# A change to a kernel

A Trainium2 kernel in raw Bass. Each change is traced through the code before it is run; then its result is given, and at the end why.

## The inputs

From the reference program:

~~~python
D_MODEL = 1024
BATCH = 1
SEQ = 512
DEPTH = 2
CHUNK = 64
HEAD_DIM = 64
A_HEADS = 8
A_LEFT_CHUNKS = 8
A_BAND = (A_LEFT_CHUNKS + 1) * CHUNK
REL_CLIP = 128
A_WIDTH = A_HEADS * HEAD_DIM
B_HEADS = 8
B_KV_HEADS = 2
B_WINDOW = 128
B_LEFT_CHUNKS = B_WINDOW // CHUNK - 1
B_BAND = (B_LEFT_CHUNKS + 1) * CHUNK
B_WIDTH = B_HEADS * HEAD_DIM
B_KV_WIDTH = B_KV_HEADS * HEAD_DIM
N_BRANCHES = 2
IN_COLS = 3 * A_WIDTH + B_WIDTH + 2 * B_KV_WIDTH + N_BRANCHES * D_MODEL
D_FF = 2816
N_EXPERTS = 8
TOP_K = 2
D_FF_EXPERT = 1408
N_DENSE = (DEPTH + 1) // 2
N_MOE = DEPTH // 2
EPS = 1e-6
NEG_INF = -1e30
kernel_name = "hybrid_chunk_relpos_swa_sink_moe"
_drawn_inputs = setup_inputs
def setup_inputs(seed: int = 0) -> dict:
    key = jax.random.key(seed)
    ks = jax.random.split(key, 20)
    def nrm(k, shape, scale):
        return jax.random.normal(k, shape, jnp.float32) * scale
    return {
        "x": nrm(ks[0], (BATCH, SEQ, D_MODEL), 1.0),
        "norm_mix": 1.0 + nrm(ks[1], (DEPTH, D_MODEL), 0.05),
        "w_in": nrm(ks[2], (DEPTH, D_MODEL, IN_COLS), D_MODEL ** -0.5),
        "b_gate": nrm(ks[3], (DEPTH, N_BRANCHES * D_MODEL), 0.1),
        "rel_bias": nrm(ks[4], (DEPTH, A_HEADS, 2 * REL_CLIP + 1), 0.1),
        "sinks": nrm(ks[5], (DEPTH, B_HEADS), 0.5),
        "w_branch_a": nrm(ks[6], (DEPTH, A_WIDTH, D_MODEL), A_WIDTH ** -0.5),
        "w_branch_b": nrm(ks[7], (DEPTH, B_WIDTH, D_MODEL), B_WIDTH ** -0.5),
        "w_out": nrm(ks[8], (DEPTH, D_MODEL, D_MODEL), D_MODEL ** -0.5),
        "norm_ffn": 1.0 + nrm(ks[9], (DEPTH, D_MODEL), 0.05),
        "ffn_w_gate": nrm(ks[10], (N_DENSE, D_MODEL, D_FF), D_MODEL ** -0.5),
        "ffn_w_up": nrm(ks[11], (N_DENSE, D_MODEL, D_FF), D_MODEL ** -0.5),
        "ffn_w_down": nrm(ks[12], (N_DENSE, D_FF, D_MODEL), D_FF ** -0.5),
        "w_router": nrm(ks[13], (N_MOE, D_MODEL, N_EXPERTS), D_MODEL ** -0.5),
        "moe_w_gate": nrm(ks[14], (N_MOE, N_EXPERTS, D_MODEL, D_FF_EXPERT), D_MODEL ** -0.5),
        "moe_w_up": nrm(ks[15], (N_MOE, N_EXPERTS, D_MODEL, D_FF_EXPERT), D_MODEL ** -0.5),
        "moe_w_down": nrm(ks[16], (N_MOE, N_EXPERTS, D_FF_EXPERT, D_MODEL), D_FF_EXPERT ** -0.5),
        "norm_final": 1.0 + nrm(ks[17], (D_MODEL,), 0.05),
    }
def setup_inputs(seed=0):
    import zlib
    import numpy as np
    out = dict(_drawn_inputs(seed))
    spreads = {}
    factors = {'b_gate': 3.989, 'rel_bias': 2.921, 'sinks': 3.804}
    for name, (base, spread) in spreads.items():
        noise = np.random.default_rng([zlib.crc32(name.encode()), seed]).standard_normal(out[name].shape)
        drawn = base * np.exp(spread * noise) if base else spread * noise
        out[name] = __import__('jax').numpy.asarray(drawn.astype(out[name].dtype))
    for name, factor in factors.items():
        out[name] = (out[name] * factor).astype(out[name].dtype)
    return out
~~~

## The kernel

This version passes the check below. Parts that the changes do not touch are left out, as marked.

~~~python
from contextlib import ExitStack
import concourse.bass as bass
from concourse import mybir
F32 = mybir.dt.float32
F32R = mybir.dt.float32r
BF16 = mybir.dt.bfloat16
U32 = mybir.dt.uint32
I32 = mybir.dt.int32
ALU = mybir.AluOpType
ACT = mybir.ActivationFunctionType
AX = mybir.AxisListType
P = 128
D = 1024
T = 512
DEPTH = 2
KD = D // P
# ... lines 17 to 19 left out
D_FF = 2816
KF = D_FF // P
EPS = 1e-6
SCALE = HD ** -0.5
# ... lines 24 to 26 left out
UNIT = 8 * P
RAW = 4
SPL = 2
# ... lines 30 to 35 left out
N_GU = 2 * KF
DOWN_TILES = (8, 8, 6)
N_DOWN = 3 * KD
N_FFN = N_GU + N_DOWN
# ... lines 40 to 45 stand in the diff
D_FFE = 1408
KFE = D_FFE // P
CHUNKS = (4, 4, 3)
# ... lines 49 to 60 left out
def build_kernel(nc, xT, g_mix, w_in, b_gate, rel_ext, sinks, w_a, w_b, w_out, g_ffn, w_gu, w_down, w_router,
                 moe_gu, moe_down, g_ffn_row, g_final_row, out):
    ctx = ExitStack()
    with ctx:
        def sb(name, shape, dt=F32, where=ctx):
            return where.enter_context(nc.sbuf_tensor(name, shape, dt))
        def sem(name):
            return ctx.enter_context(nc.semaphore(name))
        norm = sb("norm", [P, T])
# ... lines 70 to 77 left out
        gains = sb("gains", [P, 2 * DEPTH, KD])
        rms_inv = sb("rms_inv", [P, T])
        dense = ExitStack()
        xs = sb("xs", [P, KD, T], F32, dense)
        h_hi = sb("h_hi", [P, KD, T], F32R, dense)
        h_lo = sb("h_lo", [P, KD, T], F32R, dense)
        raw = sb("raw", [P, RAW, UNIT], F32, dense)
        w_hi = sb("w_hi", [P, SPL, UNIT], F32R, dense)
        w_lo = sb("w_lo", [P, SPL, UNIT], F32R, dense)
        attn = ExitStack()
# ... lines 88 to 97 left out
        q_both = sb("q_both", [P, 2 * HEADS, T], F32R, attn)
        v_both = sb("v_both", [P, TT, 2 * N_V, P], F32R, attn)
        probs = sb("probs", [P, 2, T], F32, attn)
        pT_hi = sb("pT_hi", [P, PT_BLOCKS, P], F32R, attn)
        pT_lo = sb("pT_lo", [P, PT_BLOCKS, P], F32R, attn)
        bias = norm[:, 0:2 * P]
        bias_t = sb("bias_t", [P, 2, T + 1], F32, attn)
        y_other = sb("y_other", [P, T], F32, attn)
        y_sum = sb("y_sum", [P, T], F32, attn)
        alibi = sb("alibi", [P, 2 * P], F32, attn)
        far = sb("far", [P, DEPTH, HEADS], F32, attn)
        sink = sb("sink", [P, DEPTH, HEADS], F32, attn)
# ... lines 110 to 122 stand in the diff
        m_raw = sb("m_raw", [P, M_EARLY, UNIT], F32, routed)
        m_hi = sb("m_hi", [P, M_SPL - 1, UNIT], F32R, routed)
        m_lo = sb("m_lo", [P, M_SPL - 1, UNIT], F32R, routed)
# ... lines 126 to 129 left out
        before = sb("before", [P, P], BF16, routed)
# ... lines 131 to 181 left out
        ps = ctx.enter_context(nc.psum_tensor("ps", [P, 8, T], F32))
        S_BANK, T_BANK, O_BANK, SUM_BANK = 2, 4, 6, 7
        SQ_BANK, IDLE_BANK = 2, 6
        UNIT_BANKS, LOGIT_BANK = (0, 1, 4, 5), 6
        raw_full = [sem(f"raw_full{i}") for i in range(RAW)]
        hi_ready, lo_ready = sem("hi_ready"), sem("lo_ready")
        unit_done = sem("unit_done")
# ... lines 189 to 192 left out
        drained_act, drained_dve = sem("drained_act"), sem("drained_dve")
        x_updated, squared, summed = sem("x_updated"), sem("squared"), sem("summed")
# ... lines 195 to 201 stand in the diff
        scores_ready, nmax_ready = sem("scores_ready"), sem("nmax_ready")
        exp_ready, rcp_ready, probs_ready, sink_column = sem("exp_ready"), sem("rcp_ready"), sem("probs_ready"), sem("sink_column")
        pT_ready, pT_hi_ready, pT_lo_ready, pv_done = sem("pT_ready"), sem("pT_hi_ready"), sem("pT_lo_ready"), sem("pv_done")
# ... lines 205 to 210 stand in the diff
        rows_turned, rows_copied = sem("rows_turned"), sem("rows_copied")
        h32_ready = sem("h32_ready")
# ... lines 213 to 233 left out
        mixed, mix_step, sq_ready, root_ready, inv_ready, scaled, act_out, dve_out = sem("mixed"), sem("mix_step"), sem("sq_ready"), sem("root_ready"), sem("inv_ready"), sem("scaled"), sem("act_out"), sem("dve_out")
# ... lines 235 to 261 left out
        SOON = SLOTS * EXPERTS
# ... lines 263 to 282 left out
        OUT_PIECES = ((0, 0, D), (1, 0, D), (2, 0, D), (3, 0, T), (3, T, D))
# ... lines 284 to 318 left out
        def split_of(n, c0, c1):
            return w_hi[:, n % SPL, c0:c1], w_lo[:, n % SPL, c0:c1]
        def gain_of(j):
            return j // 2 + DEPTH * (j % 2)
# ... lines 323 to 327 left out
        def unit_bank(u):
            return UNIT_BANKS[u % 4] if u < N_PROJ else u % 2
        def branch_banks(i):
# ... lines 331 to 336 stand in the diff
                          (1, 2), (1, 3), (1, 4), (1, 5), (1, 6), (1, 7))
        def halves(u):
            own, other = (slice(0, HD), slice(HD, P)), (slice(HD, P), slice(0, HD))
            if 4 <= u < 12:
                return [(own[g], q_both[:, 2 * (u - 4) + g, :], None, other[g]) for g in range(2)]
            hi, lo = (k_hi[:, 2 * u:2 * u + 2, :], k_lo[:, 2 * u:2 * u + 2, :]) if u < 4 else (kb_hi, kb_lo)
            return [(own[g], hi[:, g, :], lo[:, g, :], other[g]) for g in range(2)]
        K_UNITS = (0, 1, 2, 3, 12)
        def y_tiles(hh):
            return q_both[:, hh // 2 * 2, :], q_both[:, hh // 2 * 2 + 1, :]
        block = ctx.enter_context(nc.Block())
# ... lines 348 to 354 stand in the diff
                what, c, j, cols = UNITS[u % M_UNITS]
                src = moe_down if what == "down" else moe_gu[c]
                row = j if what == "down" else 4 * (what == "up") + j
                c0 = c if what == "down" else 0
                sp.dma_start(raw_of(u)[:, 0:cols], src[bass.ds(e, 1), row, :, c0:c0 + cols].rearrange("e p c -> p (e c)")
                             ).then_inc(m_full[u % M_RAW], 16)
            def load_x(k):
                sp.dma_start(xs[:, k, :], xT[:, k, :]).then_inc(x_in[k], 16)
            sp.dma_start(gains[:, 0:DEPTH, :], g_mix).then_inc(gains_in, 16)
# ... lines 364 to 371 left out
            sp.dma_start(bg[:], b_gate).then_inc(small_in, 16)
            for layer in range(DEPTH):
                sp.dma_start(sink[:, layer, :], bass.AP(tensor=sinks.tensor, offset=layer * HEADS, ap=[[0, P], [1, HEADS]])).then_inc(small_in, 16)
                sp.dma_start(far[:, layer, :], bass.AP(tensor=rel_ext.tensor, offset=layer * HEADS * 384,
                                                       ap=[[0, P], [384, HEADS]]), allow_slow_non_contiguous=True).then_inc(small_in, 16)
            for layer in range(DEPTH):
                n = MIX_START[layer]
                for u in range(0 if layer else RAW, U_BR):
# ... lines 380 to 384 left out
                    if n + u == RAW:
                        sp.dma_start(gains[:, DEPTH:2 * DEPTH, :], g_ffn).then_inc(gains_in, 16)
# ... lines 387 to 458 left out
        def _(pool):
# ... lines 460 to 486 left out
            def gate_lo(layer, g, half):
                n = MIX_START[layer] + U_GATE + g + 2
                c0, c1 = half * UNIT // 2, (half + 1) * UNIT // 2
                hi, lo = split_of(n, c0, c1)
                if half == 0:
                    pool.wait_ge(hi_ready, n + 1)
                    pool.wait_ge(lo_ready, n)
                ins = pool.tensor_tensor(lo, raw[:, n % RAW, c0:c1], hi.bitcast(F32), ALU.subtract)
                if half == 1:
                    ins.then_inc(lo_ready, 1)
                    pool.wait_ge(lo_ready, n + 1)
# ... lines 498 to 519 left out
            def head_hi(layer, hh):
# ... lines 521 to 523 left out
                pool.tensor_copy(y_tiles(hh)[0][r:r + HD, :], y_sum[r:r + HD, :]).then_inc(y_hi_ready, 1)
                pool.wait_ge(y_hi_ready, H + 1)
            def head_lo(layer, hh):
                H = layer * 2 * HEADS + hh
                r = step(4 * hh)["rows"]
                y_hi, y_lo = y_tiles(hh)
# ... lines 530 to 535 stand in the diff
                double_keys(layer)
                bias_rows(layer * HEADS + 1)
                bias_mask(layer * HEADS + 1)
                for hh in range(-2, 2 * HEADS - 1):
# ... lines 540 to 550 left out
                        bias_mask(layer * HEADS + hh + 4)
                    elif hh + 4 < 2 * HEADS:
                        distance_tile(layer, hh + 4)
# ... lines 554 to 559 stand in the diff
                ins.then_inc(pool_step, 1)
                pool.wait_ge(pool_step, steps[0])
# ... lines 562 to 577 left out
            pool.sem_inc(route_consts, 1)
# ... lines 579 to 653 left out
        def _(act_):
            A = act_
            def split_hi(n, cols=UNIT):
                A.wait_ge(raw_full[n % RAW], 16 * (n // RAW + 1))
                if n >= SPL:
                    A.wait_ge(unit_done, n - SPL + 1)
                A.activation(split_of(n, 0, cols)[0], raw[:, n % RAW, 0:cols], ACT.Copy).then_inc(hi_ready, 1)
# ... lines 661 to 717 left out
            for layer in range(DEPTH):
# ... lines 719 to 722 left out
                for u in range(N_PROJ):
# ... lines 724 to 730 left out
                    for own, hi, _, _ in halves(u):
                        A.activation(hi[own, :], ps[own, unit_bank(u), :], ACT.Copy,
                                     scale=SCALE if 4 <= u < 12 else 1.0).then_inc(kq_hi_ready, 1)
# ... lines 734 to 752 left out
                for tick in range(STEPS + 6):
# ... lines 754 to 783 left out
                    if tick >= 8 and tick % 4 == 0:
# ... lines 785 to 789 left out
                        A.activation(y_other[r:r + HD, :], ps[HD - r:P - r, O_BANK + hh % 2, :], ACT.Copy).then_inc(y_moved, 1)
# ... lines 791 to 794 left out
                A.activation(y_tiles(2 * HEADS - 1)[0][r:r + HD, :], y_sum[r:r + HD, :], ACT.Copy).then_inc(y_hi_ready, 1)
                for j, (which, i) in enumerate(BRANCHES):
                    A.wait_ge(unit_done, n + j + 1)
                    split_hi(n + j + 2)
                    for mm in range(2 if which else 0):
                        m = layer * KD + 2 * i + mm
                        A.wait_ge(merged32, m + 1)
                        A.activation(merged[:, 2 * (2 * i + mm), :], term(mm, 0), ACT.Copy, scale=0.5).then_inc(merged_hi, 1)
                last = n0 + N_MIX
                warm_root()
                for u in range(N_OUT):
                    n = n0 + U_OUT + u
                    A.wait_ge(unit_done, n + 1)
                    if layer == DEPTH - 1 and n + 2 == last:
                        A.wait_ge(raw_full[last % RAW], 16 * (last // RAW + 1))
                        A.wait_ge(unit_done, last - SPL + 1)
                        A.activation(router_parts()[0], router_raw, ACT.Copy).then_inc(hi_ready, 1)
# ... lines 812 to 821 left out
                    if layer == DEPTH - 1:
                        for k in H32_AT[u]:
                            if k >= 2 and k % 2 == 0:
                                A.wait_ge(lo_ready, n0 + U_OUT + 5 + (k - 2) // 2 + 1)
                            A.activation(h32(k), xs[:, k, :], ACT.Copy, scale=gains[:, gain_of(norm_i + 1), k:k + 1]).then_inc(h32_ready, 1)
# ... lines 827 to 845 stand in the diff
                        if (u + 2) % 3 == 2 and u + 2 < N_DOWN:
                            split_hi(n + 2, DOWN_TILES[2] * P)
                        else:
                            split_hi(n + 2)
# ... lines 850 to 856 left out
            A.sem_inc(m_silu_ready, SLOTS)
            A.sem_inc(y_copied, SLOTS)
            A.wait_ge(unit_done, U_ROUTER + 1)
            A.activation(logits_T, ps[0:2 * EXPERTS, LOGIT_BANK, :], ACT.Copy).then_inc(logits_ready, 1)
# ... lines 861 to 869 left out
            def turned_x(done, sl, banks=TURN_BANKS):
                for hb in range(2):
                    A.wait_ge(xt_turned, done + (2 * sl + hb + 1))
                    A.activation(xt[:, 4 * hb:4 * hb + 4, 0, slot_columns(sl)],
                                 used_columns(ps[:, banks[sl] + hb, :].rearrange("p (k c) -> p k c", c=P), sl), ACT.Copy).then_inc(xt_hi_ready, 1)
            turned_x(0, 0, FIRST_TURN_BANKS)
            turned_x(0, 1, FIRST_TURN_BANKS)
            def section(i, first, slots, last=False):
                def low_columns(which, bank, nb):
                    A.activation(m_other[:, which, 0:nb, :], ps[:, bank:bank + nb, CAP:2 * CAP], ACT.Copy).then_inc(tail_moved, 1)
                def last_high(sl):
                    for half in range(2):
                        A.activation(last_parts[sl][0][:, half * T:(half + 1) * T], ps[:, Y_BANKS[sl] + half, :],
                                     ACT.Copy).then_inc(last_hi, 1)
# ... lines 884 to 976 left out
        def _(V):
            def split_lo(n, cols=UNIT):
                V.wait_ge(hi_ready, n + 1)
                hi, lo = split_of(n, 0, cols)
                V.tensor_tensor(lo, raw[:, n % RAW, 0:cols], hi.bitcast(F32), ALU.subtract).then_inc(lo_ready, 1)
# ... lines 982 to 986 left out
            def lo_of(out, full, hi):
                return V.tensor_tensor(out, full, hi.bitcast(F32), ALU.subtract)
# ... lines 989 to 1008 left out
            def scaled(out, bank):
                return V.tensor_tensor(out, ps[:, bank, :], rms_inv[:], ALU.mult)
# ... lines 1011 to 1029 left out
            for layer in range(DEPTH):
# ... lines 1031 to 1039 left out
                for u in range(N_PROJ):
# ... lines 1041 to 1054 left out
                    for g, (own, hi, lo, other) in enumerate(halves(u)):
                        to = hi[other, :] if lo is None else lo[own, :]
                        low = V.scalar_tensor_tensor(out=to, in0=ps[own, unit_bank(u), :], scalar=SCALE if 4 <= u < 12 else 1.0,
# ... lines 1058 to 1179 left out
                for u in range(N_OUT):
                    n = n0 + U_OUT + u
                    V.wait_ge(unit_done, n + 1)
                    V.tensor_tensor(xs[:, u, :], xs[:, u, :], ps[:, T_BANK + n % 2, :], ALU.add).then_inc(x_updated, 1)
                    if layer == DEPTH - 1 and n + 2 == last:
                        V.wait_ge(hi_ready, last + 1)
                        V.tensor_tensor(router_parts()[1], router_raw, router_parts()[0].bitcast(F32), ALU.subtract).then_inc(lo_ready, 1)
                    elif layer == 0 or n + 2 < last:
                        split_lo(n + 2)
# ... lines 1189 to 1195 left out
                        expert_lo(0, u - 2)
                rms(norm_i + 1)
# ... lines 1198 to 1221 stand in the diff
                            split_lo(n + 2, DOWN_TILES[2] * P)
                        else:
                            split_lo(n + 2)
# ... lines 1225 to 1230 stand in the diff
                                sum_squares(2 * KD + m, m)
                            else:
                                sum_squares(2 * KD + m, m)
                                h_split_lo(2 * KD + m)
            V.sem_inc(m_act_ready, SLOTS)
            V.sem_inc(at_lo_ready, SLOTS)
# ... lines 1237 to 1260 left out
            V.tensor_tensor(picks[:], first_, second, ALU.add).then_inc(picks_ready, 1)
            V.tensor_tensor(r1[:, 2, :], r1[:, 1, :], r1[:, 0, :], ALU.subtract).then_inc(gap_ready, 1)
            rank, col, row, past1, past2, past3, past4, past5, past6, tails, rounds, col0 = (spot[:, j, :] for j in range(12))
# ... lines 1264 to 1298 left out
            sums = ps[:, 2, 0:2 * SOON].rearrange("p (c i) -> p c i", i=2)
# ... lines 1300 to 1323 left out
            def turned_x(done, sl, banks=TURN_BANKS):
                for hb in range(2):
                    V.wait_ge(xt_hi_ready, done + (2 * sl + hb + 1))
                    hi, lo = (xt[:, 4 * hb:4 * hb + 4, part, slot_columns(sl)] for part in range(2))
# ... lines 1328 to 1340 left out
            def section(i, first, slots, last=False):
                moves0 = T_MOVES * first
                for u in range(M_UNITS):
# ... lines 1344 to 1369 left out
                    if u in TURNED_AT:
                        c = TURNED_AT[u]
                        nb = CHUNKS[c]
                        for sl in range(slots):
                            V.wait_ge(at_hi_ready, i * 6 + (6 * first + 2 * c + (sl + 1) * SLOTS // slots))
                            hi, lo = at_parts(sl, 4 * c, 4 * c + nb)
                            full = m_act[:, 0:nb, slot_columns(sl)] if slots > 1 else ps[:, 4, 0:nb * P].rearrange("p (k c) -> p k c", c=P)
# ... lines 1377 to 1379 left out
                if last:
                    for sl in range(slots):
                        for half in range(2):
                            V.wait_ge(last_hi, 2 * sl + half + 1)
                            hi, lo = (part[:, half * T:(half + 1) * T] for part in last_parts[sl])
# ... lines 1385 to 1404 left out
            def finish(j):
                t, c0, c1 = OUT_PIECES[j]
# ... lines 1407 to 1433 left out
            with V.If(crowded > CAP):
# ... lines 1435 to 1450 left out
                def mix_more(t):
# ... lines 1452 to 1454 left out
                    V.sem_inc(mixed, 1)
# ... lines 1456 to 1464 left out
        def _(E):
            low_seen = [0]
            def unit_ready(n):
                E.wait_ge(hi_ready, n + 1)
            def tile_products(n, i, bank, hi, lo, first, final):
                wh, wl = split_of(n, i * P, (i + 1) * P)
                E.matmul(ps[:, bank, :], wh, hi, start=first, stop=False)
                E.matmul(ps[:, bank, :], wh, lo, start=False, stop=False)
                if low_seen[0] <= n:
                    E.wait_ge(lo_ready, n + 1)
                    low_seen[0] = n + 1
                return E.matmul(ps[:, bank, :], wl, hi, start=False, stop=final)
            def keep_warm(n, bank=IDLE_BANK):
                for _ in range(n):
                    E.matmul(ps[:, bank, :], idle[:], idle[:].unsqueeze(1).to_broadcast([P, TT, P]), start=True, stop=True)
            def turn_h(t):
                if t >= 3:
# ... lines 1482 to 1488 stand in the diff
                q = TT + t
                E.wait_ge(rows_copied, q - 2)
                for k in range(KD):
                    tr = E.transpose(ps[:, x_bank(q) + k // 4, (k % 4) * P:(k % 4 + 1) * P], xs[:, k, t * P:(t + 1) * P], ident[:])
                tr.then_inc(rows_turned, 1)
            def mean_square(j):
                E.wait_ge(summed, (j + 1) * KD)
                if j < 3:
                    E.matmul(ps[:, SUM_BANK, :], ones[:], norm[:], start=True, stop=True).then_inc(mean_ready, 1)
# ... lines 1498 to 1505 left out
            def x_unit(n, bank):
                unit_ready(n)
                for k in range(KD):
                    mm = h_part(n, bank, k)
                mm.then_inc(unit_done, 1)
            def first_units(n, j, banks, free):
# ... lines 1512 to 1514 left out
                mm.then_inc(unit_done, 1)
# ... lines 1516 to 1520 left out
                mm.then_inc(unit_done, 1)
# ... lines 1522 to 1544 left out
            for layer in range(DEPTH):
# ... lines 1546 to 1592 left out
                for tick in range(STEPS + 4):
# ... lines 1594 to 1616 left out
                    if tick < STEPS:
# ... lines 1618 to 1625 left out
                        hi, lo = st["keys"]
# ... lines 1627 to 1631 left out
                    if 4 <= tick:
                        pair, half = (tick - 4) // 2, tick % 2
# ... lines 1634 to 1655 left out
                for j, (which, i) in enumerate(BRANCHES):
                    if j == 0:
                        continue
                    if j == 1:
                        E.wait_ge(gate_scaled, (layer + 1) * N_GATE)
# ... lines 1661 to 1668 left out
                    mm.then_inc(unit_done, 1)
                def out_tiles(u, k0, k1):
# ... lines 1671 to 1676 left out
                    if k1 == KD:
                        mm.then_inc(unit_done, 1)
# ... lines 1679 to 1683 left out
                for u in range(2, N_OUT):
                    E.wait_ge(x_updated, 2 * layer * KD + u - 1)
# ... lines 1686 to 1698 stand in the diff
                        unit_ready(n)
                        if part == 0 and m >= 2:
                            E.wait_ge(x_updated, KD + m - 1)
                        for t in range(DOWN_TILES[part]):
                            f = 8 * part + t
                            if m == 0:
                                E.wait_ge(a_lo_ready, f + 1)
                            mm = tile_products(n, t, m % 2, a_hi[:, f, :], a_lo[:, f, :], f == 0, f == KF - 1)
                        mm.then_inc(unit_done, 1)
            E.sem_inc(at_turned, SLOTS)
            unit_ready(U_ROUTER)
            E.wait_ge(lo_ready, U_ROUTER + 1)
# ... lines 1711 to 1715 left out
            mm.then_inc(unit_done, 1)
# ... lines 1717 to 1757 left out
            def one_pass(i, first, slots, turn_next=True, opening=False):
                def products(out, hi, lo, both, sl, x, u, lo_col, n, start, stop):
                    wh, wl = hi_of(u)[:, lo_col:lo_col + n], lo_part(u)[:, lo_col:lo_col + n]
# ... lines 1761 to 1779 left out
                def feature_products(u):
                    what, c, j, cols = UNITS[u]
                    bank = (GATE_BANKS if what == "gate" else UP_BANKS)[c]
                    for k in (2 * j, 2 * j + 1):
                        for b in range(CHUNKS[c]):
                            at = (k % 2) * (cols // 2) + b * P
# ... lines 1786 to 1871 left out
            def place_last(slots):
# ... lines 1873 to 1875 left out
                for t, sl in PLACE_ORDER[slots - 1]:
                    for half in range(2):
                        if t == 0:
                            E.wait_ge(last_lo, 2 * sl + half + 1 if slots > 1 else SLOTS * (half + 1))
                        hi, lo = (part[:, half * T:(half + 1) * T] for part in last_parts[sl])
# ... lines 1881 to 1900 left out
    A, Bw = 512, 512
# ... lines 1902 to 1908 left out
    both = lambda fn, w: f(np.stack([fn(np.asarray(w)[l]) for l in range(2)]))
# ... lines 1910 to 1950 left out
~~~

## The check

Each version is built for the chip and then run in the instruction-level simulator with its race detector on. The run must end, and the outputs must be finite and agree with the reference within bounds. A version can fail by a data race, a semaphore race, a deadlock, NaN or inf, wrong values, a read of memory that it has not written, or a refusal by the build. The simulator fills memory that was never written with NaN and refuses most reads of bytes that still belong to an earlier tile.

## Change 1, to the kernel above

~~~diff
--- before.py
+++ after.py
@@ -40,6 +40,10 @@
 MIX_START = (0, N_MIX + N_FFN)
 FFN_START = N_MIX
 STEPS = 2 * HEADS * TT
+PLAIN = 2
+N_SEVEN = 7 * (KF - PLAIN)
+SEVEN0, SEVEN_END = FFN_START + 2 * PLAIN, FFN_START + N_GU
+HALF_T = T // 2
 PT_BLOCKS = 10
 U_ROUTER = MIX_START[1] + N_MIX
 EXPERTS = 8
@@ -110,13 +114,31 @@
         nfar = sb("nfar", [P, DEPTH, HEADS], F32, attn)
         bg = sb("bg", [P, DEPTH, N_GATE], F32, attn)
         stat = sb("stat", [P, 6, 4], F32, attn)
+        t_top = sb("t_top", [P, 3, 2, HALF_T], F32R, attn)
         attn.close()
+        gated_full = ExitStack()
+        full = sb("full", [P, KF, 2, T], F32, gated_full)
+        gated_full.close()
         ffn = ExitStack()
-        a_hi = sb("a_hi", [P, KF, T], F32R, ffn)
-        a_lo = sb("a_lo", [P, KF, T], F32R, ffn)
-        silu = sb("silu", [P, 2, T], F32, ffn)
-        act = sb("act", [P, 2, T], F32, ffn)
+        a_both = sb("a_both", [P, KF, 2, T], F32R, ffn)
+        a_hi, a_lo = a_both[:, :, 0, :], a_both[:, :, 1, :]
+        t_low = sb("t_low", [P, 9, 2, HALF_T], F32R, ffn)
         ffn.close()
+        sums = (norm, y_other, y_sum)
+        def t_split(t, k2):
+            if t == 3:
+                pair = slice(2 * k2, 2 * k2 + 2)
+                return h_hi[:, pair, HALF_T:T], h_lo[:, pair, HALF_T:T]
+            at = [4 * t + 2 * part + k2 for part in range(2)]
+            return [t_low[:, i, :, :] if i < 9 else t_top[:, i - 9, :, :] for i in at]
+        def h_full(k):
+            return full[:, 6 + k, 0, :]
+        def h_block(half, tokens):
+            return full[:, 6 + 4 * half:10 + 4 * half, 0, tokens].rearrange("p (a b) c -> p a b c", b=2)
+        def t_full(t):
+            return full[:, 6 + 2 * t:8 + 2 * t, 1, :].rearrange("p a (b c) -> p a b c", c=HALF_T)
+        def t_pair(t, k2):
+            return full[:, 6 + 2 * t + k2, 1, :].rearrange("p (b c) -> p b c", c=HALF_T)
         routed = ExitStack()
         x_rows = sb("x_rows", [P, TT, D], F32, routed)
         h_rows = sb("h_rows", [P, TT, D], F32, routed)
@@ -195,7 +217,7 @@
         mean_ready, norm_root, rinv_ready = (sem(n) for n in ("mean_ready", "norm_root", "rinv_ready"))
         rms_ready, h_hi_ready, h_lo_ready = sem("rms_ready"), sem("h_hi_ready"), sem("h_lo_ready")
         kq_scaled, kq_hi_ready = sem("kq_scaled"), sem("kq_hi_ready")
-        gate_scaled, ffn_scaled, up_scaled = sem("gate_scaled"), sem("ffn_scaled"), sem("up_scaled")
+        gate_scaled, ffn_scaled = sem("gate_scaled"), sem("ffn_scaled")
         vT_scaled, vT_turned, v_hi_ready, v_lo_ready = sem("vT_scaled"), sem("vT_turned"), sem("v_hi_ready"), sem("v_lo_ready")
         bias_in, bias_masked, bias_ready = sem("bias_in"), sem("bias_masked"), sem("bias_ready")
         k_doubled = sem("k_doubled")
@@ -205,6 +227,9 @@
         y_moved, y_added, y_hi_ready, y_lo_ready = sem("y_moved"), sem("y_added"), sem("y_hi_ready"), sem("y_lo_ready")
         gated, merged32, merged_hi, merged_lo = sem("gated"), sem("merged32"), sem("merged_hi"), sem("merged_lo")
         silu_ready, act_ready, a_hi_ready, a_lo_ready = sem("silu_ready"), sem("act_ready"), sem("a_hi_ready"), sem("a_lo_ready")
+        seven_hi, seven_lo, seven_done, sums_ready = sem("seven_hi"), sem("seven_lo"), sem("seven_done"), sem("sums_ready")
+        t_full_ready, t_hi_ready, t_lo_ready = sem("t_full_ready"), sem("t_hi_ready"), sem("t_lo_ready")
+        p1_kept, seven_sums, seven_lo_pool = sem("p1_kept"), sem("seven_sums"), sem("seven_lo_pool")
         out_sent = sem("out_sent")
         m_full = [sem(f"m_full{i}") for i in range(M_RAW)]
         m_hi_ready, m_lo_ready, m_done = sem("m_hi_ready"), sem("m_lo_ready"), sem("m_done")
@@ -331,6 +356,50 @@
             return (2, 4) if i % 2 == 0 else (0, 6)
         def term(m, which):
             return (probs[:, which, :], (y_sum, y_other)[which][:])[m % 2] if m % 2 == 0 else (y_sum, y_other)[which][:]
+        def seven_of(i):
+            return PLAIN + i // 7, i // 7, i % 7
+        def seven_weights(i):
+            f, q, j = seven_of(i)
+            gate, up = FFN_START + 2 * f, FFN_START + 2 * f + 1
+            low, high = slice(0, T), slice(T, UNIT)
+            return ((gate, low), (None, 1), (None, 2), (None, 0), (gate, high), (up, high), (None, 2))[j]
+        def seven_full(i):
+            n, part = seven_weights(i)
+            return sums[part][:] if n is None else raw[:, n % RAW, part]
+        SUM_STEP = (0, 2, 3, 1, 0, 0, 4)
+        def seven_split(i):
+            b, c0 = i % 4 // 2, i % 2 * T
+            return w_hi[:, b, c0:c0 + T], w_lo[:, b, c0:c0 + T]
+        SEVEN_AT = (0, 2, 6, 4, 1, 3, 7)
+        def seven_banks(f):
+            return ps[:, 4 * (f % 2):4 * (f % 2) + 4, :].rearrange("p b (h c) -> p (b h) c", c=HALF_T)
+        def seven_low_seen(i):
+            return 6 * (i // 7) + (1, 2, 3, 4, 5, 5, 6)[i % 7]
+        def half_rows(row):
+            return row.rearrange("p (h c) -> p h c", c=HALF_T)
+        def twice(half):
+            return half.unsqueeze(1).to_broadcast([P, 2, HALF_T])
+        def seven_bank(i):
+            f, q, j = seven_of(i)
+            return seven_banks(f)[:, SEVEN_AT[j], :]
+        def seven_tokens(j, k):
+            if j in (0, 4, 6):
+                kk, c0 = k + (0 if j == 0 else 4), HALF_T if j == 6 else 0
+                return h_hi[:, kk, c0:c0 + HALF_T], h_lo[:, kk, c0:c0 + HALF_T]
+            t = {1: 0, 2: 1, 3: 2, 5: 3}[j]
+            hi, lo = t_split(t, k // 2)
+            return hi[:, k % 2, :], lo[:, k % 2, :]
+        def silu_of(f):
+            return full[:, f, 0, :]
+        def act_of(f):
+            return full[:, f, 1, :]
+        first_half, second_half = slice(0, HALF_T), slice(HALF_T, T)
+        def p1_of(f):
+            return silu_of(f)[:, first_half]
+        def u2_of(f):
+            return silu_of(f)[:, second_half]
+        def u3_of(f):
+            return act_of(f)[:, second_half]
         BRANCHES = ((0, 0), (0, 1), (1, 0), (1, 1), (0, 2), (1, 2), (0, 3), (1, 3))
         GATES_AT = {4 * g: g for g in range(N_GATE)}
         FIRST_PRODUCTS = ((0, 0), (0, 1), (1, 0), (1, 1), (0, 2), (0, 3), (0, 4), (0, 5), (0, 6), (0, 7),
@@ -348,7 +417,10 @@
         @block.sync
         def _(sp):
             def load(n, src):
-                if n >= RAW:
+                if SEVEN0 <= n - RAW < SEVEN_END:
+                    sp.wait_ge(seven_lo, 6 * ((n - RAW - SEVEN0) // 2 + 1))
+                    sp.wait_ge(seven_lo_pool, (n - RAW - SEVEN0) // 2 + 1)
+                elif n >= RAW:
                     sp.wait_ge(lo_ready, n - RAW + 1)
                 sp.dma_start(raw[:, n % RAW, 0:src.shape[1]], src).then_inc(raw_full[n % RAW], 16)
             def expert_unit(e, u):
@@ -530,6 +602,33 @@
                 pool.tensor_tensor(y_lo[r:r + HD, :], y_sum[r:r + HD, :], y_hi[r:r + HD, :].bitcast(F32),
                                    ALU.subtract).then_inc(y_lo_ready, 1)
                 pool.wait_ge(y_lo_ready, H + 1)
+            def weight_sums(q, part):
+                n = SEVEN0 + 2 * q
+                gate, up = raw[:, n % RAW, :], raw[:, (n + 1) % RAW, :]
+                if part == 0:
+                    pool.wait_ge(raw_full[n % RAW], 16 * (n // RAW + 1))
+                    pool.wait_ge(raw_full[(n + 1) % RAW], 16 * ((n + 1) // RAW + 1))
+                    if q:
+                        pool.wait_ge(seven_lo, 6 * (q - 1) + 4)
+                    pool.tensor_tensor(sums[0][:], up[:, 0:T], up[:, T:UNIT], ALU.add).then_inc(sums_ready, 1)
+                    pool.wait_ge(sums_ready, 4 * q + 1)
+                    pool.tensor_tensor(sums[1][:], sums[0][:], gate[:, 0:T], ALU.subtract).then_inc(sums_ready, 1)
+                if part == 1:
+                    if q:
+                        pool.wait_ge(seven_lo, 6 * q)
+                    pool.tensor_tensor(sums[2][:], gate[:, 0:T], up[:, 0:T], ALU.subtract).then_inc(sums_ready, 1)
+                if part == 2:
+                    pool.wait_ge(sums_ready, 4 * q + 2)
+                    pool.wait_ge(seven_lo, 6 * q + 3)
+                    pool.tensor_tensor(sums[2][:], gate[:, T:UNIT], sums[1][:], ALU.subtract).then_inc(sums_ready, 1)
+            def low_on_pool(q):
+                i = 7 * q + 5
+                pool.wait_ge(seven_hi, i + 1)
+                hi, lo = seven_split(i)
+                pool.tensor_tensor(lo, seven_full(i), hi.bitcast(F32), ALU.subtract).then_inc(seven_lo_pool, 1)
+            def act_lo_on_pool(f):
+                pool.wait_ge(a_hi_ready, f + 1)
+                pool.tensor_tensor(a_lo[:, f, :], act_of(f), a_hi[:, f, :].bitcast(F32), ALU.subtract).then_inc(a_lo_ready, 1)
             for layer in range(DEPTH):
                 bias_rows(layer * HEADS)
                 bias_mask(layer * HEADS)
@@ -554,6 +653,24 @@
                     if hh >= 0:
                         after_step(layer, 4 * hh + 11)
                         head_lo(layer, hh)
+                if layer == 0:
+                    pool.wait_ge(h32_ready, KD)
+                    pool.wait_ge(t_full_ready, 2)
+                    pool.tensor_tensor(t_full(2), h_block(0, second_half), h_block(0, first_half), ALU.subtract).then_inc(t_full_ready, 1)
+                    pool.tensor_tensor(t_full(3), h_block(1, first_half), t_full(0), ALU.subtract).then_inc(t_full_ready, 1)
+                    for part in range(3):
+                        weight_sums(0, part)
+                    for q in range(1, KF - PLAIN + 1):
+                        if q < KF - PLAIN:
+                            weight_sums(q, 0)
+                        low_on_pool(q - 1)
+                        if q < KF - PLAIN:
+                            weight_sums(q, 1)
+                        if q > 1:
+                            act_lo_on_pool(PLAIN + q - 2)
+                        if q < KF - PLAIN:
+                            weight_sums(q, 2)
+                    act_lo_on_pool(KF - 1)
             steps = [0]
             def one(ins):
                 steps[0] += 1
@@ -827,19 +944,60 @@
                 if layer == 0:
                     root(norm_i + 1)
                     split_hi(FFN_START + 2)
-                    for u in range(N_GU):
-                        n = FFN_START + u
+                    def token_parts_hi(ts):
+                        for t in ts:
+                            A.wait_ge(t_full_ready, (2, 1, 3, 4)[t])
+                            for k2 in range(2):
+                                A.activation(t_split(t, k2)[0], t_pair(t, k2), ACT.Copy).then_inc(t_hi_ready, 1)
+                    def silu(f):
+                        A.wait_ge(ffn_scaled, f + 1)
+                        A.activation(silu_of(f), silu_of(f), ACT.Silu).then_inc(silu_ready, 1)
+                    def act_hi(f):
+                        A.wait_ge(act_ready, f + 1)
+                        A.activation(a_hi[:, f, :], act_of(f), ACT.Copy).then_inc(a_hi_ready, 1)
+                    def seven_high(i):
+                        n, part = seven_weights(i)
+                        if n is None:
+                            A.wait_ge(sums_ready, 4 * (i // 7) + SUM_STEP[i % 7])
+                        else:
+                            A.wait_ge(raw_full[n % RAW], 16 * (n // RAW + 1))
+                        A.activation(seven_split(i)[0], seven_full(i), ACT.Copy).then_inc(seven_hi, 1)
+                    for k in range(KD):
+                        A.activation(h_full(k), xs[:, k, :], ACT.Copy, scale=gains[:, gain_of(1), k:k + 1]).then_inc(h32_ready, 1)
+                    for u in range(2 * PLAIN):
+                        n, f = FFN_START + u, u // 2
                         A.wait_ge(unit_done, n + 1)
+                        if u == 1:
+                            split_hi(n + 2)
+                        if u >= 2:
+                            seven_high(2 * u - 4)
+                            seven_high(2 * u - 3)
+                        if u % 2 == 0:
+                            silu(f)
+                        else:
+                            act_hi(f)
                         if u:
-                            split_hi(n + 2)
-                        f = u // 2
-                        if u % 2 == 0:
-                            A.wait_ge(ffn_scaled, f + 1)
-                            A.activation(silu[:, f % 2, :], silu[:, f % 2, :], ACT.Silu).then_inc(silu_ready, 1)
-                        else:
-                            A.wait_ge(act_ready, f + 1)
-                            A.activation(a_hi[:, f, :], act[:, f % 2, :], ACT.Copy).then_inc(a_hi_ready, 1)
+                            token_parts_hi(((0, 1), (2,), (3,))[u - 1])
+                    for i in range(N_SEVEN):
+                        f, q, j = seven_of(i)
+                        A.wait_ge(seven_done, i + 1)
+                        if j == 0:
+                            A.activation(p1_of(f), seven_bank(i), ACT.Copy).then_inc(p1_kept, 1)
+                        if i + 4 < N_SEVEN:
+                            seven_high(i + 4)
+                        elif i % 2:
+                            n = SEVEN_END + (i + 4 - N_SEVEN) // 2
+                            A.wait_ge(raw_full[n % RAW], 16 * (n // RAW + 1))
+                            A.activation(w_hi[:, n % SPL, :], raw[:, n % RAW, :], ACT.Copy).then_inc(hi_ready, 1)
+                        if j == 0 and q:
+                            silu(f - 1)
+                        if j == 3 and q:
+                            act_hi(f - 1)
+                        if j == 5:
+                            A.sem_inc(hi_ready, 2)
+                    silu(KF - 1)
                     warm_root()
+                    act_hi(KF - 1)
                     for u in range(N_DOWN):
                         n = FFN_START + N_GU + u
                         A.wait_ge(unit_done, n + 1)
@@ -1198,24 +1356,69 @@
                 if layer == 0:
                     split_lo(FFN_START + 2)
                     V.wait_ge(rms_ready, norm_i + 2)
-                    for u in range(N_GU):
-                        n = FFN_START + u
-                        f = u // 2
+                    def token_parts_lo(ts):
+                        for t in ts:
+                            for k2 in range(2):
+                                V.wait_ge(t_hi_ready, 2 * t + k2 + 1)
+                                hi, lo = t_split(t, k2)
+                                lo_of(lo, t_pair(t, k2), hi).then_inc(t_lo_ready, 1)
+                    def act_lo(f):
+                        V.wait_ge(a_hi_ready, f + 1)
+                        lo_of(a_lo[:, f, :], act_of(f), a_hi[:, f, :]).then_inc(a_lo_ready, 1)
+                    def gated_up(f, up):
+                        V.wait_ge(silu_ready, f + 1)
+                        V.tensor_tensor(act_of(f), silu_of(f), up, ALU.mult).then_inc(act_ready, 1)
+                    def seven_low(i):
+                        V.wait_ge(seven_hi, i + 1)
+                        hi, lo = seven_split(i)
+                        lo_of(lo, seven_full(i), hi).then_inc(seven_lo, 1)
+                    for u in range(2 * PLAIN):
+                        n, f = FFN_START + u, u // 2
                         V.wait_ge(unit_done, n + 1)
                         if u % 2 == 0:
-                            scaled(silu[:, f % 2, :], UNIT_BANKS[u % 4]).then_inc(ffn_scaled, 1)
-                        else:
-                            if f >= 2:
-                                V.wait_ge(a_lo_ready, f - 1)
-                            scaled(act[:, f % 2, :], UNIT_BANKS[u % 4]).then_inc(up_scaled, 1)
+                            scaled(silu_of(f), UNIT_BANKS[u]).then_inc(ffn_scaled, 1)
+                        if u == 0:
+                            V.wait_ge(h32_ready, KD)
+                            V.tensor_tensor(t_full(1), h_block(1, second_half), h_block(0, second_half), ALU.subtract).then_inc(t_full_ready, 1)
+                            V.wait_ge(t_full_ready, 1)
+                            V.tensor_tensor(t_full(0), t_full(1), h_block(0, first_half), ALU.add).then_inc(t_full_ready, 1)
+                        if u == 1:
+                            split_lo(n + 2)
+                        if u >= 2:
+                            seven_low(2 * u - 4)
+                            seven_low(2 * u - 3)
+                        if u % 2:
+                            gated_up(f, ps[:, UNIT_BANKS[u], :])
+                            act_lo(f)
                         if u:
-                            split_lo(n + 2)
-                        if u % 2 == 1:
-                            V.wait_ge(silu_ready, f + 1)
-                            V.wait_ge(up_scaled, f + 1)
-                            V.tensor_tensor(act[:, f % 2, :], silu[:, f % 2, :], act[:, f % 2, :], ALU.mult).then_inc(act_ready, 1)
-                            V.wait_ge(a_hi_ready, f + 1)
-                            lo_of(a_lo[:, f, :], act[:, f % 2, :], a_hi[:, f, :]).then_inc(a_lo_ready, 1)
+                            token_parts_lo(((0, 1), (2,), (3,))[u - 1])
+                    for i in range(N_SEVEN):
+                        f, q, j = seven_of(i)
+                        V.wait_ge(seven_done, i + 1)
+                        banks = seven_banks(f)
+                        if j == 1:
+                            V.wait_ge(p1_kept, q + 1)
+                            V.tensor_tensor(u2_of(f), p1_of(f), seven_bank(i), ALU.add).then_inc(seven_sums, 1)
+                        if j == 3:
+                            V.wait_ge(seven_sums, 4 * q + 1)
+                            V.tensor_tensor(full[:, f, :, second_half], twice(u2_of(f)), banks[:, 4:7:2, :], ALU.add).then_inc(seven_sums, 1)
+                        if j == 5:
+                            V.wait_ge(seven_sums, 4 * q + 2)
+                            V.tensor_tensor(half_rows(act_of(f)), twice(u3_of(f)), banks[:, 3:5, :], ALU.add).then_inc(seven_sums, 1)
+                        if j == 6:
+                            V.tensor_tensor(half_rows(silu_of(f)), half_rows(silu_of(f)), banks[:, 1:8:6, :], ALU.add).then_inc(seven_sums, 1)
+                        if i + 4 < N_SEVEN and j != 1:
+                            seven_low(i + 4)
+                        elif i + 4 >= N_SEVEN and i % 2:
+                            split_lo(SEVEN_END + (i + 4 - N_SEVEN) // 2)
+                        if j == 6:
+                            V.wait_ge(seven_sums, 4 * q + 4)
+                            V.tensor_tensor(silu_of(f), silu_of(f), rms_inv[:], ALU.mult).then_inc(ffn_scaled, 1)
+                        if j == 2 and q:
+                            gated_up(f - 1, act_of(f - 1))
+                        if j == 4:
+                            V.sem_inc(lo_ready, 2)
+                    gated_up(KF - 1, act_of(KF - 1))
                     for u in range(N_DOWN):
                         n = FFN_START + N_GU + u
                         if (u + 2) % 3 == 2 and u + 2 < N_DOWN:
@@ -1225,6 +1428,8 @@
                         if u % 3 == 2:
                             m = u // 3
                             V.wait_ge(unit_done, n + 1)
+                            scaled(ps[:, m % 2, :], m % 2).then_inc(ffn_scaled, 1)
+                            V.wait_ge(ffn_scaled, KF + m + 1)
                             V.tensor_tensor(xs[:, m, :], xs[:, m, :], ps[:, m % 2, :], ALU.add).then_inc(x_updated, 1)
                             if u == N_DOWN - 1:
                                 h_split_lo(2 * KD + m)
@@ -1482,7 +1687,7 @@
                     E.wait_ge(rows_copied, t - 2)
                 for k in range(KD):
                     if t == 0:
-                        E.wait_ge(h32_ready, k + 1)
+                        E.wait_ge(h32_ready, KD + k + 1)
                     tr = E.transpose(ps[:, x_bank(t) + k // 4, (k % 4) * P:(k % 4 + 1) * P], h32(k)[:, t * P:(t + 1) * P], ident[:])
                 tr.then_inc(rows_turned, 1)
             def turn_x(t):
@@ -1686,13 +1891,32 @@
                     out_tiles(u, 0, KD)
                 if layer == 0:
                     first_units(FFN_START, 1, UNIT_BANKS, KD)
-                    for u in range(2, N_GU):
-                        f = u // 2
-                        if f >= 2:
-                            E.wait_ge(ffn_scaled if u % 2 == 0 else up_scaled, f - 1)
-                        x_unit(FFN_START + u, UNIT_BANKS[u % 4])
-                    E.wait_ge(ffn_scaled, KF)
-                    E.wait_ge(up_scaled, KF - 1)
+                    for u in range(2, 2 * PLAIN):
+                        x_unit(FFN_START + u, UNIT_BANKS[u])
+                    for i in range(N_SEVEN):
+                        f, q, j = seven_of(i)
+                        E.wait_ge(seven_hi, i + 1)
+                        if j == 0 and q < 2:
+                            E.wait_ge(act_ready, q + 1)
+                        if j == 0 and q >= 2:
+                            E.wait_ge(seven_sums, 4 * (q - 1))
+                        if q == 0 and j in (1, 2, 3, 5):
+                            E.wait_ge(t_lo_ready, (2, 4, 6, 0, 8)[j - 1])
+                        for k in range(4):
+                            wh, wl = (part[:, k * P:(k + 1) * P] for part in seven_split(i))
+                            hi, lo = seven_tokens(j, k)
+                            E.matmul(seven_bank(i), wh, hi, start=k == 0, stop=False)
+                            E.matmul(seven_bank(i), wh, lo, start=False, stop=False)
+                            if k == 0:
+                                if j == 5:
+                                    E.wait_ge(seven_lo_pool, q + 1)
+                                else:
+                                    E.wait_ge(seven_lo, seven_low_seen(i))
+                            mm = E.matmul(seven_bank(i), wl, hi, start=False, stop=k == 3)
+                        mm.then_inc(seven_done, 1)
+                        if j == 6:
+                            E.sem_inc(unit_done, 2)
+                    E.wait_ge(seven_sums, 4 * (KF - PLAIN - 1))
                     for u in range(N_DOWN):
                         n = FFN_START + N_GU + u
                         m, part = u // 3, u % 3
~~~

### Trace

1. The hunks in order.
   - Constants: PLAIN=2, N_SEVEN=140, SEVEN0=FFN_START+4, SEVEN_END=FFN_START+44, HALF_T=256.
   - SBUF: `t_top` joins attn. `full` (90112 B) is closed before `a_both` opens at the same bytes, and `t_low` follows. `norm`, `y_other` and `y_sum` become `sums`.
   - Semaphores: `up_scaled` goes; the seven_*, t_*, `p1_kept` and `sums_ready` ones arrive.
   - Helpers: operands and PSUM half-bank slots of seven products.
   - SP: raw reuse waits on `seven_lo` and `seven_lo_pool`.
   - Pool: weight sums, two token sums, low parts.
   - ACT, V and PE: four plain units, then 140 products; V also scales the down output. The `h32_ready` wait shifts by KD.

2. Algebra. With A11,A12 = gate low/high, A21,A22 = up low/high, Pool makes S1=A21+A22, S2=S1-A11, S3=A11-A21, S4=A12-S2. Tokens: t1=B22-B12, t0=t1+B11, t2=B12-B11, t3=B21-t0. Products j=0..6 are P1, P6, P7, P5, P2, -P4, P3, in slots 0,2,6,4,1,3,7. j=3 forms U2+P5 and U2+P7. j=5 adds slots 3 and 4 to U3. j=6 adds slots 1 and 7. The results are gate = (P1+P2, U2+P5+P3) and up = (U3-P4, U3+P5), which are the Winograd formulas. `up` is left unscaled and the down sum is multiplied by `rms_inv`, which commutes with the contraction. The values agree.

3. Memory. `a_hi[f]` lies on `silu_of(f)` and `a_lo[f]` on `act_of(f)`. `act_hi` waits `act_ready`, after silu was read, and `a_lo` is elementwise in place. `h_full` and `t_full` use f=6..13. Pool's reads of them end at `t_full_ready` 4, which ACT waits at u=3, and V has read every `t_pair` before q=4. `t_split(3)` overwrites `h_hi[0:4, 256:512]`; no product reads B12, and ACT has waited for all four plain units. Indices for t=0..2 reach 11, that is 9+3 tiles. ffn ends at 90112+18432=108544. From q_both through pT_lo the printed attn tiles give 67584 B; with k_hi and k_lo at 32768 and kb at 8192 (declarations left out) that is 108544, so `bias_t` and the sums stay outside. The whole total cannot be formed from the printed lines.

4. Are `h_full` sources final? ACT passes all `unit_done` waits of the output units and `root(norm_i + 1)`, which needs the mean over every updated xs. The token sums follow `h32_ready` KD. V posts 1 and 2 on `t_full_ready`; Pool waits 2 before posting 3 and 4. Pool writes `norm` only afterwards, when `rms_ready` already held on V.

5. Split slots. i=0 uses w_hi slot 0, low half. FFN_START=18+16+8+8=50 is even, so unit FFN_START+2 used slot 0 and its `unit_done` is waited at u=2. Product i+4 reuses the half of i after `seven_done` i+1. At i=137 ACT writes all of slot 0 for SEVEN_END; 136 and 137 used slot 0 and are done. At 139 slot 1 is free as well.

6. Counts. V makes lows for j=0,1,2,3,4,6: 6 per q, matching `seven_low_seen`. j=5 is on Pool. `sums[0]` is rewritten after `seven_lo` 6(q-1)+4, `sums[2]` after 6q and then 6q+3; each covers the last reader. ACT's SUM_STEP values 2,3,1,4 match Pool's order S1,S2,S3,S4. SP frees raw at 6(q+1) plus Pool q+1, and S4's own read precedes its low.

7. Deadlock in a middle q? Pool runs sums(q,0), low(q-1), sums(q,1), act_lo(PLAIN+q-2), sums(q,2). The last waits 6q+3, the low of j=2, made by V at j=5 of q-1, whose product needs the Pool low already made. `a_hi_ready` comes at j=3 of q-1, earlier. The order advances.

8. End. `hi_ready` before i=137 is SEVEN_END-2; the activation gives +1 and `sem_inc(hi_ready, 2)` at i=138 gives SEVEN_END+1. V waits for that at i=137. PE's product 138 needs only ACT and Pool, so it goes on. `lo_ready` gains 1+2 at i=137, so SEVEN_END+1 needs both. `unit_done` gains 2 per q, reaching SEVEN_END. `seven_sums` 76 frees banks 0..3 of f=20 before the down units use banks 0 and 1.

9. Low parts of a: V makes f=0,1 and Pool the others. Pool's f=2 waits `a_hi_ready` 3, which follows V's `gated_up(2)`, after `act_lo(1)`. The increments are ordered.

10. Do two engines meet in a PSUM bank? j=4 shares bank 0 with j=0; PE waits `seven_hi` of j=4, issued after ACT's copy of P1. j=5 (slot 3) shares bank 1 with j=1 (slot 2), which V reads at its j=1 step. PE's latest wait on V before j=5 is the low of j=4, made at V's j=0 step; j=5's low is Pool's. No wait orders that read. Likewise j=6 (slot 7) shares bank 3 with slot 6, read by V at j=3, while the low of j=6 was made at j=2. The Trainium skill's PSUM page says different columns of one bank and quadrant still collide in time. The bytes are disjoint, and PE has three products (36 matmuls of 256 columns) between j=1 and j=5, two between j=3 and j=6. V's work in that interval is shorter, so actual overlap is unlikely; a strict bank-order check would object.

11. One more overlap: `V.tensor_tensor(full[:, f, :, second_half], twice(u2_of(f)), ...)`. Its output row 0 is the bytes of `u2_of(f)`, which the input repeats for row 1. A streaming engine would read U2+P5 for row 1 and U3 would be wrong on f=2..21. A simulator that evaluates the whole input before storing gives the intended values. The printed lines do not settle which. The j=5 form is harmless in either reading, since its overlapping row comes last.

12. Reuse of `h32_ready`: layer 0 adds KD, and PE's `KD + k + 1` accounts for it. The two-free-dimension and three-free-dimension views, the stride-0 input and the single PSUM input per V instruction are legal.

13. Weighing. Counts, aliases and algebra close. The riskiest new access is V's j=1 and j=3 reads beside PE's j=5 and j=6 writes, with byte-disjoint slots and several products of slack; next is the repeated in-place input. Neither is certain to be caught by the check, so a pass is more likely than not, with a bank race as the first alternative.

Verdict before the run: it passes the check (chance of passing: 62 in 100).

### Result

The version failed with a data race.

~~~text
PsumBankConflict: PSUM bank conflict (core 0): PE WRITE(ps) and the earlier DVE READ(ps) both use PSUM bank 1, partitions 0-31, and nothing orders them: the earlier instruction is DVE instruction #541 and engine PE is only synchronized with DVE instructions through #540.
Prior Instruction I-7895 : DVE TensorTensor wait:S[p1_kept]>=1 out=[dt.float32@full_set+2304:[[22528, 128], [1, 256]]] in=[dt.float32@full_set+2048:[[22528, 128], [1, 256]], dt.float32@ps_set+512:[[4096, 128], [1, 256]]] op=AluOpType.add  update:S[seven_sums]++1
Current Instruction I-13315 :  PE Matmult wait:S[t_lo_ready]>=8 out=[dt.float32@ps_set+768:[[4096, 128], [1, 256]]] in=[dt.float32r@h_hi_set+256:[[4096, 128], [1, 256]], dt.float32r@w_hi_set+512:[[2048, 128], [1, 128]]] start_tensor_calc=True stop_tensor_calc=False tile_size=(128, 128) tile_position=(0, 0) 
~~~

## Trying a fix

Step 10 found this. The DVE read at +512 is q=0, j=1's `seven_sums` addition; PE's write at +768 is j=5, both bank 1. Likewise j=6 meets j=3's read in bank 3. PE needs `seven_sums` 4q+1 and 4q+2 before those products.

~~~diff
--- before.py
+++ after.py
@@ -1903,4 +1903,6 @@
                         if q == 0 and j in (1, 2, 3, 5):
                             E.wait_ge(t_lo_ready, (2, 4, 6, 0, 8)[j - 1])
+                        if j >= 5:
+                            E.wait_ge(seven_sums, 4 * q + j - 4)
                         for k in range(4):
                             wh, wl = (part[:, k * P:(k + 1) * P] for part in seven_split(i))
~~~

PE's j=5 now follows the j=1 read, and j=6 the j=3 read. Neither V step needs the product that waits for it, so no cycle forms, even at q=19. All `seven_sums` increments come from V in order. Bank 0 is already ordered through `seven_hi`. The remaining risk is a fault hidden so far, chiefly the repeated in-place input of step 11, which the simulator probably evaluates before storing. A pass is likelier than not. Chance of passing: 77 in 100.

The patched version stopped with an error in the simulator.

~~~text
RuntimeError: an output partially overlaps an input of the same instruction, and the engine reads and writes as it goes rather than reading the whole input first, so it would read bytes it has already written. Use disjoint tensors, an exact alias, or a layout whose writes trail its reads.
~~~

### A second try, on top of the first

The first fault is gone: the bank conflict no longer stops the run, and a second fault that it hid shows. The message names no instruction, but step 11 has its pattern. V's j=3 output row 0 is `u2_of(f)`, all 256 columns, and `twice(u2_of(f))` reads those bytes again for row 1, after they were overwritten. `u2_of`, placed in `silu_of(f)`'s second half, set it off. U2 must lie where it is overwritten only in its last read. In `act_of(f)`'s second half, row 0 writes elsewhere, and row 1 reads and writes each element in place. The j=5 form already has that order, with `u3_of(f)` in its last row. U2 has no other reader, and j=6 still finds U2+P5 in `silu_of(f)`.

~~~diff
--- before.py
+++ after.py
@@ -398,5 +398,5 @@
             return silu_of(f)[:, first_half]
         def u2_of(f):
-            return silu_of(f)[:, second_half]
+            return act_of(f)[:, second_half]
         def u3_of(f):
             return act_of(f)[:, second_half]
~~~

Writes now trail reads in j=3 as in j=5, and the formulas, counts and waits stay. U2 enters `act_of(f)` two products earlier; for f=6 to 13, V has long passed the last `t_pair` reads there. No space is added. The remaining risks are that the simulator refuses the j=5 form too, since the message names no instruction, or that a later fault appears. A pass is likelier than not. Chance of passing: 80 in 100.

The patched version passed the check.

The last run confirms both edits together, though not on a chip; the placement of U2 was never run without the waits. Both faults are cured, at the price that PE can no longer start j=5 ahead of V's j=1 add, nor j=6 ahead of its j=3 add. The first try's "probably evaluates before storing" is false: the simulator refused the overlap. Moving U2 is not the only cure: two adds at j=3, the one into `u3_of(f)` first, would keep U2 intact in its old place until its last read; that was not run.

## Why change 1 failed

The Trainium skill's PSUM page gives the rule: two engines on one bank and quadrant at the same time collide even at disjoint columns. Before the change, each unit filled a whole bank, and PE reused it after `ffn_scaled` or `up_scaled`. A chip would be harmed if V's j=1 read were still running when PE, three products later, began j=5, or its j=3 read when PE, two products later, began j=6.

An output may share input bytes only where no later read needs them. The old `silu` and `act` steps used exact aliases.

The trace in hindsight. Step 10 found the pair and then discounted it: "V's work in that interval is shorter, so actual overlap is unlikely". Step 13 carried this into the pass, treating several products of slack as if they ordered the accesses. The check asks whether anything orders them, and step 10 had already said that a strict check would object. The count 5 from `seven_low_seen` and the `seven_lo_pool` branch at j=5 were enough to forecast the bank conflict.

Step 11 rightly doubted the repeated in-place input and rightly held the j=5 form harmless, but left the simulator's answer open. The first try's run refused such an overlap, and the patched version passes with U2 moved and the j=5 form unchanged. On a chip that streams elements the old placement would likely give a wrong U3; not run. Step 13's "Neither is certain to be caught by the check" is false: both faults stopped a run. Its "Counts, aliases and algebra close" is false for the aliases, since the j=3 output overwrote U2 before its second read.

To carry over. When products of two PSUM halves share a bank, list for each PE write the last wait that covers the other engine's read of the neighbouring half. Distance in matmuls orders nothing, and a low part moved to another engine takes its ordering with it. For an output that overlaps a repeated input, check that no byte is read again after it is written.
